# A change to a kernel

A Trainium2 kernel in raw Bass. Each change is traced through the code before it is run; then its result is given, and at the end why.

## The inputs

From the reference program:

~~~python
D_MODEL = 2048
BATCH = 1
SEQ = 256
DEPTH = 1
HEAD_DIM = 128
NSA_HEADS = 8
NSA_KV_HEADS = 2
CMP_LEN = 32
CMP_STRIDE = 16
CMP_HIDDEN = 2 * HEAD_DIM
SEL_BLOCK = 64
SEL_TOP_N = 16
NSA_WINDOW = 512
NSA_Q_CHUNK = 64
SWA_HEADS = 8
SWA_KV_HEADS = 2
SWA_WINDOW = 128
MOBA_HEADS = 8
MOBA_KV_HEADS = 2
MOBA_BLOCK = 256
MOBA_TOP_K = 3
MOBA_Q_CHUNK = 16
BAND_BLOCK = 128
N_BUCKETS = 32
BUCKET_MAX_DIST = 128
TOTAL_HEADS = NSA_HEADS + SWA_HEADS + MOBA_HEADS
N_BRANCHES = 3
MIX_WIDTH = NSA_HEADS * HEAD_DIM
D_FF = 4 * D_MODEL
RMS_EPS = 1e-6
NEG_INF = -1e30
FORCE_SCORE = 1e30
TINY = 1e-30
SPLIT_POINTS = tuple(int(v) for v in np.cumsum(SPLIT_SIZES)[:-1])
D_IN = sum(SPLIT_SIZES)
MEM_LEN = 256
EPS = 1e-6
POOL_WINDOWS = (2, 4, 8, 16)
POOL_GROUP_DIM = D_MODEL // 8
POOL_DIM = POOL_GROUP_DIM * len(POOL_WINDOWS)
HGRN_DK = 128
HGRN_DV = 128
HGRN_HEADS = D_MODEL // 256
HGRN_DIM = HGRN_HEADS * HGRN_DK
MIX_DIM = POOL_DIM + HGRN_DIM
IN_DIM = POOL_DIM + 4 * HGRN_DIM
def setup_inputs(seed=0):
    out = dict(first_inputs(seed))
    for name, value in second_inputs(seed + 1).items():
        if name != "x":
            out[name + "_2"] = value
    return out
def setup_inputs(seed=0):
    import zlib
    import numpy as np
    out = dict(_drawn_inputs(seed))
    spreads = {}
    factors = {'cmp_pos': 2.849,
     'swa_sinks': 8.0,
     'norm_mix': 7.232,
     'pool_scale_2': 3.863,
     'hgrn_norm_2': 8.0,
     'norm_xattn_2': 6.613,
     'norm_mem_2': 4.675,
     'norm_final_2': 7.973,
     'norm_mlp': 3.277,
     'norm_ffn_2': 8.0}
    for name, (base, spread) in spreads.items():
        noise = np.random.default_rng([zlib.crc32(name.encode()), seed]).standard_normal(out[name].shape)
        drawn = base * np.exp(spread * noise) if base else spread * noise
        out[name] = jnp.asarray(drawn.astype(out[name].dtype))
    for name, factor in factors.items():
        out[name] = (out[name] * factor).astype(out[name].dtype)
    return out
~~~

## The kernel

This version passes the check below. Parts that the changes do not touch are left out, as marked.

~~~python
from contextlib import ExitStack, contextmanager
import itertools
import math
import numpy as np
import concourse.bass as bass
from concourse import mybir
from concourse.alu_op_type import AluOpType as ALU
F32 = mybir.dt.float32
F32R = mybir.dt.float32r
U32 = mybir.dt.uint32
I32 = mybir.dt.int32
ACT = mybir.ActivationFunctionType
AX = mybir.AxisListType
ENG = mybir.EngineType
P = 128
D = 2048
S = 256
NH = S // P
DK = D // P
HD = 128
HEADS = 8
KVH = 2
GRP = HEADS // KVH
# ... lines 24 to 26 left out
TINY = 1e-30
N_CMP = (S - 32) // 16 + 1
CMP_LEN = 32
N_EXP = 16
HALF = P // 2
RAW_SLOTS = 8
WIDE_SLOTS = 16
HL_SLOTS = 4
# ... lines 35 to 37 left out
class Count:
    loop = None
    def __init__(self, ctx, nc, name, start=1):
        self.h, self.name, self.n, self.used = ctx.enter_context(nc.semaphore(name)), name, start, 0
        if start:
            nc.gpsimd.sem_inc(self.h, start)
    def now(self):
        if Count.loop and Count.loop[1].get(self.name):
            it, per = Count.loop
            return it * per[self.name] + (self.n + self.used)
        return self.n + self.used
    def inc(self, instruction, by=1):
        instruction.then_inc(self.h, by)
        if Count.loop:
            assert self.name in Count.loop[1], self.name
            self.used += by
        else:
            self.n += by
        return self.now()
def build(nc, a, out):
    ctx = ExitStack()
    with ctx:
        def sb(name, shape, dt=F32):
            return ctx.enter_context(nc.sbuf_tensor(name, shape, dt))
# ... lines 62 to 68 left out
        XH = sb("XH", [P, 32, S], F32R)
        XL = sb("XL", [P, 32, S], F32R)
        X = sb("X", [P, NH, D])
        Y = sb("Y", [P, NH * D])
        IDENT = sb("IDENT", [P, P])
        SWH = sb("SWH", [P, DK * 24], F32R)
        SWL = sb("SWL", [P, DK * 24], F32R)
        GATE = sb("GATE", [P, NH, 24])
        GAIN = sb("GAIN", [P, 6, DK])
        SMALL = sb("SMALL", [P, 512])
# ... lines 79 to 84 left out
        PS = ctx.enter_context(nc.psum_tensor("PS", [P, 8, 512], F32))
        Y3 = Y[:, :].rearrange("p (h n) -> p h n", h=NH)
        def work(name, at, n, *dims):
            assert at + n <= WORK.shape[1], name
            v = WORK[:, at:at + n]
# ... lines 90 to 96 stand in the diff
        XKV = dram("xkv", 2 * D)
        raw_in = [ctx.enter_context(nc.semaphore(f"raw_in{k}")) for k in range(RAW_SLOTS // 2)]
        wide_in = [ctx.enter_context(nc.semaphore(f"wide_in{k}")) for k in range(WIDE_SLOTS // 2)]
        hi_done = ctx.enter_context(nc.semaphore("hi_done"))
        lo_done = ctx.enter_context(nc.semaphore("lo_done"))
        pe_done = ctx.enter_context(nc.semaphore("pe_done"))
        ld = [count(f"ld{i}") for i in range(6)]
# ... lines 104 to 107 left out
        s_act = count("s_act")
        s_dve = count("s_dve")
        s_pool = count("s_pool")
        s_pe = count("s_pe")
        s_tp = count("s_tp")
        s_hi = count("s_hi")
        s_lo = count("s_lo")
        @contextmanager
        def loop(n, per):
            names = {c.name: c for c in counts}
            before = {c.name: c.n for c in counts}
            with nc.Fori(0, n, engines=MAIN) as it:
                Count.loop = (it, per)
                yield it
                Count.loop = None
            bad = {c.name: c.used for c in counts if c.used != per.get(c.name, 0)}
            assert not bad, bad
            for c in counts:
                c.n = before[c.name] + n * c.used
                c.used = 0
        def A(i):
            return s_act.inc(i)
        def V(i):
            return s_dve.inc(i)
        def T(i):
            return s_pe.inc(i)
        def stream_load(plan):
            b = 0
            for passes, tiles in plan:
                def body(it, base, n=2 * len(tiles)):
                    for k, (w, index) in enumerate(tiles):
                        first = base + 2 * k
                        slot = first % RAW_SLOTS
                        sp.wait_ge(lo_done, it * n + (first + 2))
                        src = w[bass.ds(index(it), 1)].rearrange("t p n -> p (t n)")
                        sp.dma_start(RAW[:, slot:slot + 2, :].rearrange("p s n -> p (s n)"), src).then_inc(raw_in[slot // 2], 16)
# ... lines 144 to 151 left out
        def stream_experts(plan, ring):
            b = experts
            for passes, tiles in plan:
                n = 2 * len(tiles)
                assert n % WIDE_SLOTS == 0
                for it in range(passes):
                    for k, (w, index) in enumerate(tiles):
                        slot = (b - experts) % WIDE_SLOTS
                        if b - experts < RAW_SLOTS:
                            sp.wait_ge(lo_done, b + 2)
                        elif b - experts == RAW_SLOTS:
                            sp.wait_ge(pe_done, experts + HL_SLOTS)
                        elif b - experts >= WIDE_SLOTS:
                            sp.wait_ge(lo_done, b + 2 + RAW_SLOTS - WIDE_SLOTS)
                        src = w[index(it)]
                        sp.dma_start(ring[:, slot:slot + 2, :].rearrange("p s n -> p (s n)"), src).then_inc(wide_in[slot // 2], 16)
# ... lines 168 to 173 left out
        at = {"b": 0, "stage": 0, "split_to": experts}
        held = []
        ring = {"now": {"raw": RAW, "in": raw_in, "slots": RAW_SLOTS, "from": 0, "hi": HI, "lo": LO, "pieces": HL_SLOTS, "lead": LEAD}}
        def split(b, it=0, per=0):
# ... lines 178 to 181 left out
            act.wait_ge(r["in"][k // 2], it * (16 * per // r["slots"]) + 16 * ((b - r["from"]) // r["slots"] + 1))
            act.wait_ge(pe_done, it * per + (b + 1 + HL_SLOTS - r["pieces"]))
            act.activation(r["hi"][:, hl, :], r["raw"][:, k, :], ACT.Copy).then_inc(hi_done, 1)
            dve.wait_ge(hi_done, it * per + (b + 1))
            dve.tensor_tensor(r["lo"][:, hl, :], r["raw"][:, k, :], r["hi"][:, hl, :].bitcast(F32), ALU.subtract).then_inc(lo_done, 1)
        class Stage:
# ... lines 188 to 191 left out
            def end(self):
                assert self.k == self.n, (self.k, self.n)
                at["b"] += self.passes * self.n
                at["stage"] += 1
            def gemm(self, blocks, kt0, pair, cols=W512, m=P, lhs=None, hooks={}, ready=None, hold=0, part=None):
# ... lines 197 to 234 left out
        bank_free = [1, 1, 1, 1]
        def transpose_split(src, nk, kt0, gain=None, banks=(4, 5, 6, 7), j0=0):
# ... lines 237 to 311 left out
        def square_sums(src, ready=None):
# ... lines 313 to 324 left out
        def normalize(src, ready=None):
# ... lines 326 to 328 left out
        SUMS = SMALL[:, 448:464].rearrange("p (w h c) -> p w h c", w=2, h=2)
# ... lines 330 to 371 left out
        def store(pair, ready, slot, dst, func=ACT.Copy):
# ... lines 373 to 377 left out
        def add_to_x(pair, ready, cols):
            dve.wait_ge(pe_done, ready)
            ev[pair].inc(dve.tensor_tensor(X[:, :, cols], pair_ap(pair), X[:, :, cols], ALU.add))
        def cols_of(t, c, n=W512):
            return t[:, :, bass.ds(c, n)].rearrange("h p n -> p h n")
# ... lines 383 to 395 left out
        def small_split(n):
            act.wait_ge(sw[2].h, sw[2].now())
            act.wait_ge(s_pe.h, s_pe.now())
# ... lines 399 to 401 left out
        def small_gemm(n, t, kt0=0):
            pe.wait_ge(s_dve.h, t)
            for i in range(4):
                pe.wait_ge(s_lo.h, bank_free[i])
# ... lines 406 to 411 left out
            act.wait_ge(s_pe.h, T(mm))
            pe.wait_ge(s_act.h, A(act.activation(SMALL[0:n, 192:448], PS[0:n, 7, 0:S], ACT.Copy)))
# ... lines 414 to 416 left out
        def fence():
            marks = [A(act.drain()), V(dve.drain()), T(pe.drain())]
# ... lines 419 to 422 left out
        for h in range(NH):
            sp.dma_start(X[:, h, :], a["x"][0, h * P:(h + 1) * P, :]).then_inc(ld[1].h, 16)
            ld[1].n += 16
        dve.sem_inc(lo_done, RAW_SLOTS)
        pe.sem_inc(pe_done, HL_SLOTS)
# ... lines 428 to 434 left out
        BIAS = work("bias", 2048, 24 * 256, 24)
# ... lines 436 to 438 left out
        def bias_table():
            pe.wait_ge(sw[0].h, sw[0].now())
            t = T(pe.matmul(PS[0:24, 3, :], REL, OH, start=True, stop=True))
            dve.wait_ge(s_pe.h, t)
# ... lines 443 to 454 left out
        store(0, s.gemm(8, 0, 0, hooks=hooks1, ready=ready1), 0, cols_of(PROJ, 0))
        s.end()
        t = small_gemm(24, small_split(24))
        act.wait_ge(s_pe.h, t)
        A(act.activation(GATE[:, :, :].rearrange("p h n -> p (h n)"), PS[:, 7, 0:48], ACT.Sigmoid))
        for passes, c0 in ((2, 512), (3, 2560)):
            with loop(passes, {"ev0": 1, "ev1": 1, "st0": 16, "st1": 16}) as it:
                s = Stage(it)
                for u in range(2):
                    store(u, s.gemm(8, 0, u), u, cols_of(PROJ, it * 1024 + (c0 + u * 512)))
            s.end()
        all_stored()
        KT = work("kT", 8192, 256)
# ... lines 468 to 477 stand in the diff
        dve.wait_ge(sw[1].h, sw[1].now())
        gate_cols = [0]
        def gate_unit(pair, hooks, base=0, it=None):
            s = Stage(0 if it is None else it)
            r = s.gemm(8, 0, pair, hooks=hooks)
            store(pair, r, pair, cols_of(SGATE, gate_cols[0] if it is None else it * 512 + gate_cols[0]), ACT.Sigmoid)
            return s
# ... lines 485 to 491 stand in the diff
        NC2 = 2 * N_CMP
        pe_done_of = {}
        act.wait_ge(s_dve.h, s_dve.now())
        for w in range(2):
            ld[4].inc(act.dma_start(POS[:, w, :], a["cmp_pos"][w]), 16)
# ... lines 497 to 503 left out
        def compress_in(w):
# ... lines 505 to 509 left out
            dve.wait_ge(s_pe.h, t)
# ... lines 511 to 514 left out
            for g in range(KVH):
                for q in range(2):
                    src = KTC[:, g * S + 16 * q:g * S + 16 * q + 240].rearrange("p (c r) -> p r c", r=16)
# ... lines 518 to 531 left out
        for w in range(2):
# ... lines 533 to 537 left out
            act.wait_ge(pe_done, pe_done_of[w])
            ev[1 + w].inc(act.activation(HC[0:NC2, :] if w == 0 else Y[0:NC2, 1792:2048], PS[0:NC2, 2 + 2 * w, 0:256],
                                         ACT.Gelu_apprx_tanh))
        def compress_T(w):
# ... lines 542 to 546 left out
            dve.wait_ge(s_pe.h, t)
            V(dve.tensor_copy(HCT[:, :, 0:NC2], PS[:, 7, 0:64].rearrange("p (k c) -> p k c", k=2)[:, :, 0:NC2]))
        def compress_out(w):
            pe.wait_ge(s_dve.h, s_dve.now())
            if w == 0:
# ... lines 552 to 554 left out
                dve.wait_ge(s_pe.h, t)
                V(dve.tensor_copy(KC[:, :, 0:N_CMP], PS[:, 6, 0:NC2].rearrange("p (g c) -> p g c", g=2)))
            else:
                for g in range(KVH):
                    for k in range(2):
                        mm = pe.matmul(PS[0:N_CMP, 6, g * P:(g + 1) * P], HCT[:, k, g * N_CMP:(g + 1) * N_CMP],
                                       W2[:, 1, k, :], start=k == 0, stop=k == 1)
                t = T(mm)
                dve.wait_ge(s_pe.h, t)
                V(dve.tensor_copy(VC[0:N_CMP, :, :], PS[0:N_CMP, 6, 0:256].rearrange("p (g c) -> p g c", g=2)))
# ... lines 565 to 572 stand in the diff
            dve.memset(SMALL[:, 64:304], NEG)
            dve.drain()
            n0 = 7
            dve.tensor_copy(cb4[:, 0, :, 0:n0], BIAS[:, 0:HEADS, P + 31:P + 31 + 16 * (n0 - 1) + 1:16])
            dve.tensor_copy(cb4[:, 1, :, :], BIAS[:, 0:HEADS, 31:31 + 16 * (N_CMP - 1) + 1:16])
# ... lines 578 to 580 left out
        def cmp_load(g):
            act.wait_ge(s_pe.h, s_pe.now())
            ld[1].inc(act.dma_start(AQ, cols_of(PROJ, 512 * g)), 16)
        def cmp_q(g):
# ... lines 585 to 591 left out
            act.wait_ge(s_pe.h, t)
            A(act.activation(CQT[:, 4 * g:4 * g + 4, :].rearrange("p i n -> p (i n)"),
                             PS[:, 4:6, :].rearrange("p a n -> p (a n)"), ACT.Copy))
        def cmp_logits():
# ... lines 596 to 603 left out
            dve.wait_ge(s_pe.h, t)
# ... lines 605 to 611 left out
        def cmp_softmax():
# ... lines 613 to 618 left out
            dve.drain()
            dve.tensor_scalar(CR, CR, TINY, None, ALU.max)
            dve.drain()
            dve.reciprocal(CR, CR)
            dve.drain()
# ... lines 624 to 820 stand in the diff
                act.wait_ge(s_dve.h, s_dve.now())
                for m in range(3):
                    ld[2].inc(act.dma_start(GS[:, m, :].rearrange("p (h n) -> p h n", h=2),
                                            cols_of(SGATE, it * 1024 + (m * D + cc * 512))), 16)
                gl = ld[2].now()
# ... lines 826 to 832 stand in the diff
                    g3, t3 = (v[:, m, :].rearrange("p (h n) -> p h n", h=2) for v in (GS, TM))
                    if m == 0:
                        ev[m].inc(dve.tensor_tensor(y, pair_ap(m), g3, ALU.mult))
                        dve.drain()
# ... lines 837 to 842 left out
        def project_add(of_y=False):
            s = Stage()
            hooks, ready = {}, None
            if of_y:
                lead, hooks, ready = first_unit(None)
# ... lines 848 to 860 left out
        def down(s, pairs=(1, 2, 1, 2), kt0=16, after=None):
            pe.wait_ge(s_lo.h, state["hidden"])
# ... lines 863 to 867 left out
        HB = work("hb", 0, 1024, 2)
        SG = work("sg", 1024, 1024)
        def relu_square(r):
            act.wait_ge(pe_done, r)
            act.wait_ge(s_tp.h, s_tp.now())
# ... lines 873 to 875 left out
        def hidden_T(t):
            pe.wait_ge(s_act.h, t)
            bank_free[2] = bank_free[3] = s_lo.now()
            act.wait_ge(pe_done, down_done())
# ... lines 880 to 882 left out
        def norm_first(gain, src=None, then={}):
            fence()
            factors_of_x(src is not None)
            lead, hooks, ready = first_unit(gain, scaled=(X, R1ST) if src is None else (src, R2ND), then=then)
            lead()
            return dict(hooks=hooks, ready=ready)
        FG = work("fg", 8192, 2048)
        first = norm_first(GAIN[:, 1, :])
# ... lines 891 to 906 left out
        down(s, after=lambda c: column_sums(c, FG))
        s.end()
        MEM = work("mem", 2048, 4096, 2)
        def x_normed(q):
            c = slice(q * 256, (q + 1) * 256)
            for h in range(NH):
                ins = dve.scalar_tensor_tensor(out=X[:, h, c], in0=X[:, h, c], scalar=R1ST[:, h:h + 1], in1=FG[:, c],
# ... lines 914 to 918 left out
        def mem_norm():
            for e in (act, dve):
                e.wait_ge(s_tp.h, s_tp.now())
# ... lines 922 to 927 left out
        beside = {q: (lambda q=q: x_normed(q)) for q in range(7)}
        beside[7] = lambda: (x_normed(7), mem_norm())
        first = norm_first(GAIN[:, 2, :], Y3, beside)
        s = Stage()
        store(0, s.gemm(8, 0, 0, **first), 0, cols_of(PROJ2, 0))
        store(1, s.gemm(8, 0, 1, hooks={2 + j: (lambda j=j: mem_T(j)) for j in range(4)}), 1, cols_of(PROJ2, 512))
# ... lines 934 to 944 left out
        for dst, src in ((PU, cols_of(PROJ2, 0, 1024)), (BAND, a["band"].rearrange("g (h p) n -> p g h n", p=P)),
                         (PW, a["pool_w_2"][0].rearrange("g (k p) n -> p g k n", p=P)), (PSC, a["pool_scale_2"]),
                         (MASK, a["levels"].rearrange("l p n -> p l n")), (L2, a["hgrn_lb_logits_2"]),
                         (HG, a["hgrn_norm_2"][0].partition_broadcast(P))):
# ... lines 949 to 994 left out
        store(0, s.gemm(8, 0, 0, hooks={c: (lambda c=c: pool_mean(c)) for c in range(8)}), 0, cols_of(PROJ2, 4096))
# ... lines 996 to 998 left out
        store(1, s.gemm(8, 0, 1, hooks=mix), 1, cols_of(PROJ2, 4608))
# ... lines 1000 to 1011 left out
        SC = work("sc", 5120, 1536, 4)
# ... lines 1013 to 1020 left out
            def loads():
                act.wait_ge(s_pe.h, s_pe.now())
                ld[1].inc(act.dma_start(VV, cols_of(PROJ2, g * 512 + 3072)), 16)
                if g == 0:
                    hgrn_load(1)
            def transposes():
                pe.wait_ge(ld[1].h, q_gates if g == 0 else ld[1].now())
                pe.wait_ge(s_dve.h, s_dve.now())
                pe.wait_ge(m_mixL.h, m_mixL.now())
                pe.wait_ge(s_lo.h, s_lo.now())
                for src, bank in zip(GATES[g], (4, 6)):
                    for i in range(4):
                        for h in range(NH):
                            mm = pe.transpose(PS[:, bank + i // 2, (i % 2) * S + h * P:(i % 2) * S + h * P + P],
                                              src[:, h, i * P:(i + 1) * P], IDENT[:, :])
                act.wait_ge(s_pe.h, T(mm))
                A(act.activation(EE[0], q_ps, ACT.Sigmoid))
                A(act.activation(KK, f_ps, ACT.Sigmoid, scale=-1.0))
                A(act.activation(AA, f_ps, ACT.Sigmoid))
# ... lines 1040 to 1184 left out
        MO = work("mo", 8192, 1024, 2)
# ... lines 1186 to 1214 left out
            def transposes():
                pe.wait_ge(*state["query"])
                pe.wait_ge(m_kv[u % 2].h, 32 * (u // 2 + 1))
                pe.wait_ge(m_head.h, u)
                pe.wait_ge(s_lo.h, s_lo.now())
                for src, bank in ((MK[u % 2], 6), (MQ, 4)):
                    for i in range(4):
                        for h in range(NH):
                            mm = pe.transpose(PS[:, bank + i // 2, (i % 2) * S + h * P:(i % 2) * S + h * P + P],
                                              src[:, h, i * P:(i + 1) * P], IDENT[:, :])
                m_kqT.inc(mm)
                act.wait_ge(m_kqT.h, u + 1)
                act.wait_ge(m_score.h, u)
                m_qT.inc(act.activation(MQT.rearrange("p i n -> p (i n)"), PS[:, 4:6, :].rearrange("p a n -> p (a n)"), ACT.Copy))
                dve.wait_ge(m_kqT.h, u + 1)
                m_kT.inc(dve.tensor_copy(MKT.rearrange("p i n -> p (i n)"), PS[:, 6:8, :].rearrange("p a n -> p (a n)")))
# ... lines 1231 to 1247 left out
            def probs_T():
                pe.wait_ge(m_exp.h, u + 1)
                for k in range(2):
                    for h in range(NH):
                        mm = pe.transpose(PS[:, 7, k * S + h * P:k * S + h * P + P], MP[:, h, k * P:(k + 1) * P], IDENT[:, :])
                act.wait_ge(m_pT.h, m_pT.inc(mm))
                act.wait_ge(m_value.h, u)
                m_pTc.inc(act.activation(MPT.rearrange("p k n -> p (k n)"), PS[:, 7, :], ACT.Copy))
            def values():
                pe.wait_ge(m_pTc.h, u + 1)
                for h in range(NH):
                    for k in range(2):
                        mm = pe.matmul(PS[:, 4 + h, :], MPT[:, k, h * P:(h + 1) * P], MV[u % 2][:, k, :], start=k == 0, stop=k == 1)
                dve.wait_ge(m_exp.h, u + 1)
                dve.reciprocal(M3, M2)
                dve.drain()
                dve.wait_ge(m_value.h, m_value.inc(mm))
                dve.wait_ge(s_tp.h, s_tp.now())
                for h in range(NH):
                    ins = dve.tensor_scalar(MO[:, h, :], PS[:, 4 + h, :], M3[:, h:h + 1], None, ALU.mult)
                m_head.inc(ins)
            def result():
                pe.wait_ge(m_head.h, u + 1)
                bank_free[:] = [s_lo.now()] * 4
                state["hidden", u] = transpose_split(MO, 4, 16 + 4 * u, banks=(6, 7))
                if u + 2 < heads:
                    kv_load(u + 2)
            return query, {2: transposes, 3: scores, 5: probs_T, 6: values}, result
        def add_head(u, hooks={}, after=None):
# ... lines 1277 to 1284 left out
        TRI, ONES, IOTA = (Y[:, c:c + P] for c in (2304, 2432, 2560))
# ... lines 1286 to 1339 left out
        extra, result = norm_first(GAIN[:, 3, :]), None
# ... lines 1341 to 1363 left out
        mm = router_part(3)
# ... lines 1365 to 1377 left out
        FG = sb("FINAL", [P, 2048])[:, :]
        stream_experts(plan[-2:], WIDE)
        COMB = GATE[:, :, 0:16]
# ... lines 1381 to 1464 left out
        XS = pair_memory.enter_context(nc.sbuf_tensor("XS", [P, DK, 256], F32))
# ... lines 1466 to 1640 left out
        def scatter(n, after=None):
# ... lines 1642 to 1656 left out
        with nc.If(full == 0):
# ... lines 1658 to 1662 left out
            for c in (0, 3, 1, 2):
                t = slice(c * 512, (c + 1) * 512)
                for h in range(NH):
                    o, r = X[:, h, t], R1ST[:, h:h + 1]
                    if c < 2:
                        ins = act.activation(o, o, ACT.Copy, scale=r)
                    elif c == 2:
                        ins = dve.tensor_scalar(o, o, r, None, ALU.mult)
                    else:
                        ins = dve.scalar_tensor_tensor(out=o, in0=o, scalar=r, in1=FG[:, t], op0=ALU.mult, op1=ALU.mult)
                if c < 2:
                    sp.wait_ge(s_act.h, A(ins))
                else:
                    sp.wait_ge(s_dve.h, V(ins))
                st[0].inc(sp.dma_start(out[0, :, t].rearrange("(h p) n -> p h n", p=P), X[:, :, t]), 16)
        pair_memory.close()
        with ExitStack() as dense_memory:
            HB = dense_memory.enter_context(nc.sbuf_tensor("HB", [P, NH, 512], F32))[:, :, :]
            SG = dense_memory.enter_context(nc.sbuf_tensor("SG", [P, 1024], F32))[:, :]
            HI2, LO2 = (dense_memory.enter_context(nc.sbuf_tensor(n, [P, 2, BLK], F32R)) for n in ("HI2", "LO2"))
            def expert_hidden(e, gate, up):
                act.wait_ge(pe_done, gate[1])
# ... lines 1685 to 1690 left out
                dve.wait_ge(pe_done, up[1])
                dve.wait_ge(s_tp.h, s_tp.now())
                for h in range(NH):
                    ins = dve.scalar_tensor_tensor(out=HB[:, h, :], in0=pair_ap(up[0])[:, h, :], scalar=COMB[:, h, bass.ds(e, 1)],
# ... lines 1695 to 1697 left out
            def expert_T(t, kt0):
                pe.wait_ge(s_dve.h, t)
                bank_free[0] = bank_free[1] = s_lo.now()
                act.wait_ge(pe_done, down_done())
                state["hidden"] = transpose_split(HB, 4, kt0, banks=(4, 5))
            def dense_pair(s, it):
# ... lines 1704 to 1711 left out
                pe.wait_ge(s_lo.h, state["hidden"])
                for c in range(4):
                    add_to_x(c % 2, s.gemm(4, 0, c % 2), slice(c * 512, (c + 1) * 512))
            with nc.Else():
# ... lines 1716 to 1724 left out
                lead, hooks, ready = first_unit(GAIN[:, 5, :], 16, scaled=(X, R1ST))
# ... lines 1726 to 1728 left out
                pe.wait_ge(s_lo.h, ready[7])
# ... lines 1730 to 1743 left out
                for q in range(4):
                    c = slice(q * 512, (q + 1) * 512)
                    for h in range(NH):
                        ins = dve.scalar_tensor_tensor(out=X[:, h, c], in0=X[:, h, c], scalar=R1ST[:, h:h + 1], in1=FG[:, c],
                                                       op0=ALU.mult, op1=ALU.mult)
                    act.wait_ge(s_dve.h, V(ins))
# ... lines 1750 to 1753 left out
def make_plan(a):
    plan = []
    def unit(w, group, per=0, tall=D // W512, at=0):
        return [(a[w], lambda it, j=j: it * (per * tall) + (at + group * tall + j)) for j in range(tall)]
    def rows(w, r0, tall, per=1):
        return [(a[w], lambda it, c=c: it * per + (c * tall + r0)) for c in range(4)]
# ... lines 1760 to 1766 stand in the diff
    for group in (0, 2):
        plan.append((1, sum((unit("w_branch", group + u, 0, 2, 8 * m) for u in range(2) for m in range(3)), [])))
    def square(w):
        plan.append((1, unit(w, 0) + unit(w, 1)))
        plan.append((1, unit(w, 2) + unit(w, 3)))
# ... lines 1772 to 1785 left out
    for passes, first in ((N_EXP // 2 - 1, 0), (1, N_EXP // 2 - 1)):
# ... lines 1787 to 1822 left out
LAYOUT.update({w: tiled for w in ("w_in", "w_branch", "w_out", "w_mlp_in", "w_mlp_out", "w_in_2", "xattn_wkv", "w_out_2",
                                  "xattn_wq_2", "xattn_wo_2", "w_gate_2", "w_up_2", "w_down_2")})
LAYOUT["cmp_w1"] = lambda w: tiled(w, 1024, 256)
LAYOUT["cmp_pos"] = lambda v: np.asarray(v)[0].transpose(0, 2, 1)
def kernel(**inputs):
# ... lines 1828 to 1832 left out
    w_in = np.asarray(inputs["w_in"])[0]
# ... lines 1834 to 1845 left out
~~~

## The check

Each version is built for the chip and then run in the instruction-level simulator with its race detector on. The run must end, and the outputs must be finite and agree with the reference within bounds. A version can fail by a data race, a semaphore race, a deadlock, NaN or inf, wrong values, a read of memory that it has not written, or a refusal by the build. The simulator fills memory that was never written with NaN and refuses most reads of bytes that still belong to an earlier tile.

## Change 1, to the kernel above

~~~diff
--- before.py
+++ after.py
@@ -90,7 +90,6 @@
             return v.rearrange("p (a b) -> p a b", a=dims[0]) if dims else v
         def dram(name, cols):
             return nc.dram_tensor(name, (NH, P, cols), F32, kind="Internal").ap()
-        BROUT = dram("branches", 3072)
         BTAB = nc.dram_tensor("btab", (24, 384), F32, kind="Internal").ap()
         BROWS = nc.dram_tensor("brows", (P, 24, 384), F32, kind="Internal").ap()
         PROJ, SGATE, PROJ2 = dram("proj", 5632), dram("sgate", 3 * D), dram("proj2", 5120)
@@ -468,10 +467,7 @@
         AQ = work("aq", 8448, 1024, 2)
         AK = work("ak", 9472, 256, 2)
         AV = work("av", 9728, 256, 2)
-        OA = AQ
         LG = Y[:, 0:1536].rearrange("p (i n) -> p i n", i=4)
-        PT = Y[:, 1536:3072].rearrange("p (i n) -> p i n", i=4)
-        QT = Y[:, 3072:4096].rearrange("p (i n) -> p i n", i=4)
         SINK, MX, NM, RS, RI, ES = (SMALL[:, 8 * i:8 * i + 8] for i in range(6))
         ld[0].inc(act.dma_start(SINK, a["swa_sinks"].rearrange("a n -> (a n)").partition_broadcast(P)), 16)
         dve.wait_ge(ld[0].h, ld[0].now())
@@ -485,7 +481,7 @@
         POS = Y[:, 0:64].rearrange("p (w l) -> p w l", w=2)
         W2 = Y[:, 64:576].rearrange("p (w k n) -> p w k n", w=2, k=2)
         KC = Y[:, 576:576 + 32].rearrange("p (g c) -> p g c", g=2)
-        VC = Y[:, 608:608 + 256].rearrange("p (g d) -> p g d", g=2)
+        VC = work("vc", 9984, 256, 2)
         HC = Y[:, 864:864 + 256]
         HCT = Y[:, 1120:1120 + 64].rearrange("p (k c) -> p k c", k=2)
         KTC = work("ktc", 8192, 256 + 256)
@@ -565,8 +561,9 @@
         CQT = Y[:, 2048:4096].rearrange("p (i n) -> p i n", i=8)
         CL = Y[:, 1184:1184 + 240]
         CM = Y[:, 1424:1424 + 240]
-        CPT = work("cpt", 9472, 512, 2)
         CR = SMALL[:, 304:320]
+        CP = SMALL[:, 64:304]
+        state = {}
         cl4, cm4, cb4 = (v.rearrange("p (h i c) -> p h i c", h=2, i=8) for v in (CL, CM, SMALL[:, 64:304]))
         cl3, cm3 = (v.rearrange("p (i c) -> p i c", i=16) for v in (CL, CM))
         def cmp_bias():
@@ -624,197 +621,227 @@
             gates = GATE[:, :, :].rearrange("p h (i b) -> p h i b", b=3)
             dve.tensor_tensor(CR.rearrange("p (h i) -> p h i", h=2), CR.rearrange("p (h i) -> p h i", h=2), gates[:, :, :, 0], ALU.mult)
             dve.drain()
-            V(dve.tensor_tensor(cl3, cl3, CR.unsqueeze(2).to_broadcast([P, 16, N_CMP]), ALU.mult))
-        def cmp_pT(i0):
-            pe.wait_ge(s_dve.h, s_dve.now())
-            pe.wait_ge(s_act.h, s_act.now())
-            for i in range(2):
-                for h in range(NH):
-                    o = (h * HEADS + i0 + i) * N_CMP
-                    mm = pe.transpose(PS[0:N_CMP, 6, (i * 2 + h) * P:(i * 2 + h + 1) * P], CL[:, o:o + N_CMP], IDENT[:, :])
-            t = T(mm)
-            act.wait_ge(s_pe.h, t)
-            A(act.activation(CPT[0:N_CMP, :, :].rearrange("p i n -> p (i n)"), PS[0:N_CMP, 6, :], ACT.Copy))
-        def cmp_pv(i0):
-            pe.wait_ge(s_act.h, s_act.now())
-            for i in range(2):
-                for h in range(NH):
-                    c = (i0 + i) % GRP
-                    mm = pe.matmul(PS[:, 4 + h, c * P:c * P + P], CPT[0:N_CMP, i, h * P:h * P + P],
-                                   VC[0:N_CMP, i0 // GRP, :], start=True, stop=True)
-            t = T(mm)
-            if i0 % GRP == 2:
-                dve.wait_ge(s_pe.h, t)
-                t = V(dve.tensor_copy(OA[:, :, :], PS[:, 4:6, :]))
-                act.wait_ge(s_dve.h, t)
-                ld[2].inc(act.dma_start(cols_of(BROUT, 512 * (i0 // GRP)), OA), 16)
-                act.wait_ge(ld[2].h, ld[2].now())
+            state["cmp"] = V(dve.tensor_tensor(CP.rearrange("p (i c) -> p i c", i=16), cl3, CR.unsqueeze(2).to_broadcast([P, 16, N_CMP]),
+                                               ALU.mult))
         hk = {0: [lambda: compress_T(0), lambda: cmp_load(0)], 1: [lambda: compress_out(0), cmp_bias], 2: [lambda: compress_T(1)],
               3: [lambda: compress_out(1), lambda: cmp_q(0)], 4: [lambda: cmp_load(1)], 6: [lambda: cmp_q(1)], 7: [cmp_logits]}
         def both(hk):
             return {k: (lambda v=v: [f() for f in v]) for k, v in hk.items()}
         gate_unit(0, both(hk)).end()
         gate_cols[0] += 512
-        hk = {0: [cmp_softmax], 2: [lambda: cmp_pT(0)], 3: [lambda: cmp_pv(0)], 4: [lambda: cmp_pT(2)], 5: [lambda: cmp_pv(2)],
-              6: [lambda: cmp_pT(4)], 7: [lambda: cmp_pv(4)]}
-        gate_unit(1, both(hk)).end()
-        gate_cols[0] += 512
-        hk = {0: [lambda: cmp_pT(6)], 1: [lambda: cmp_pv(6)]}
-        gate_unit(0, both(hk)).end()
-        gate_cols[0] += 512
-        def attention(q0, k0, v0, head0, sink, gate, out0, accumulate, slot):
-            per = {"ld1": 48, "s_pe": 4, "s_act": 4, "s_dve": 5, "ev0": 1, "st0": 16, "ld2": 16 * (accumulate + (slot is None))}
-            if slot is not None:
-                per.update(s_tp=2, s_hi=2, s_lo=2)
-            with loop(KVH, per) as g:
-                def loads():
-                    act.wait_ge(s_pe.h, s_pe.now())
-                    act.wait_ge(s_dve.h, s_dve.now())
-                    if slot is not None:
-                        act.wait_ge(s_tp.h, s_tp.now())
-                    act.wait_ge(ld[2].h, ld[2].now())
-                    ld[1].inc(act.dma_start(AQ, cols_of(PROJ, g * 512 + q0)), 16)
-                    ld[1].inc(act.dma_start(AK, cols_of(PROJ, g * P + k0, P)), 16)
-                    ld[1].inc(act.dma_start(AV, cols_of(PROJ, g * P + v0, P)), 16)
-                def transposes():
-                    pe.wait_ge(s_dve.h, s_dve.now())
-                    pe.wait_ge(ld[1].h, ld[1].now())
-                    if slot is not None:
-                        pe.wait_ge(s_lo.h, s_lo.now())
+        nsa_kv = [tuple(XH[:, 24 + 4 * v + n, :].rearrange("p (h n) -> p h n", h=2).bitcast(F32) for v in range(2)) for n in range(4)]
+        early = tuple(work(f"early{c}", c, n, 2) for c, n in ((2048, 1024), (3072, 256), (3328, 256)))
+        late = tuple(work(f"late{c}", c, n, 2) for c, n in ((4096, 1024), (5120, 256), (5376, 256)))
+        beside = tuple(XL[:, k0:k1, :].rearrange("p a b -> p (a b)").rearrange("p (h n) -> p h n", h=2).bitcast(F32)
+                       for k0, k1 in ((24, 28), (28, 29), (29, 30)))
+        wide_qkv = [beside, early, (AQ, AK, AV), late]
+        PT = [v.rearrange("p (i n) -> p i n", i=4) for v in (work("pt", 8448, 1536), Y[:, 1536:3072])]
+        QT = Y[:, 3072:4096].rearrange("p (i n) -> p i n", i=4)
+        CPT = work("cpt0", 1024, 512), work("cpt1", 1536, 512)
+        OT = work("ot", 2048, 2048).rearrange("p (g h i n) -> p g h i n", g=2, h=2, i=4)
+        a_nsa = Count(ctx, nc, "a_nsa", 0)
+        a_wide = [Count(ctx, nc, f"a_wide{k}", 0) for k in range(4)]
+        a_T = Count(ctx, nc, "a_T", 0)
+        a_q = Count(ctx, nc, "a_q", 0)
+        a_k = Count(ctx, nc, "a_k", 0)
+        a_logit = Count(ctx, nc, "a_logit", 0)
+        a_max = Count(ctx, nc, "a_max", 0)
+        a_exp = Count(ctx, nc, "a_exp", 0)
+        a_cmpT = Count(ctx, nc, "a_cmpT", 0)
+        a_cmp = Count(ctx, nc, "a_cmp", 0)
+        a_prob = Count(ctx, nc, "a_prob", 0)
+        a_probT = Count(ctx, nc, "a_probT", 0)
+        a_pTa = Count(ctx, nc, "a_pTa", 0)
+        a_pTd = Count(ctx, nc, "a_pTd", 0)
+        a_value = Count(ctx, nc, "a_value", 0)
+        a_high = Count(ctx, nc, "a_high", 0)
+        a_done = Count(ctx, nc, "a_done", 0)
+        def nsa_load():
+            for n, (k0, v0) in enumerate(((1536, 1792), (2048, 2304)) * 2):
+                for dst, c in zip(nsa_kv[n], (k0, v0)):
+                    a_nsa.inc(act.dma_start(dst, cols_of(PROJ, n // 2 * P + c, P)), 16)
+        def wide_load(k):
+            q0, k0, v0 = ((2560, 3584, 3840), (4096, 5120, 5376))[k // 2]
+            if k in (1, 3):
+                act.wait_ge(a_max.h, 4 if k == 1 else 6)
+            if k == 2:
+                act.wait_ge(a_value.h, 5)
+            g = k % 2
+            for dst, c, n in zip(wide_qkv[k], (g * 512 + q0, g * P + k0, g * P + v0), (512, P, P)):
+                a_wide[k].inc(act.dma_start(dst, cols_of(PROJ, c, n)), 16)
+        def attend(n):
+            nsa = n < 4
+            g = n // 2 if nsa else n % 2
+            head0, gate, sink = (g * GRP, 1 + n % 2, False) if nsa else (8 + 8 * (n // 2 - 2) + g * GRP, 0, n < 6)
+            first, last = not nsa or n % 2 == 0, not nsa or n % 2 == 1
+            kk, vv = nsa_kv[n] if nsa else wide_qkv[n - 4][1:]
+            qt = CQT[:, 4 * g:4 * g + 4, :] if nsa else QT
+            pt = PT[0] if nsa else PT[1]
+            def transposes():
+                if nsa:
+                    pe.wait_ge(a_nsa.h, 128)
+                    pe.wait_ge(s_act.h, state["ready"][0])
+                    pe.wait_ge(s_dve.h, state["ready"][1])
+                else:
+                    pe.wait_ge(a_wide[n - 4].h, 48)
                     for i in range(GRP):
                         for h in range(NH):
                             pe.transpose(PS[:, 4 + i // 2, (i % 2) * S + h * P:(i % 2) * S + h * P + P],
-                                         AQ[:, h, i * P:(i + 1) * P], IDENT[:, :])
-                    for h in range(NH):
-                        mm = pe.transpose(PS[:, 6, h * P:h * P + P], AK[:, h, :], IDENT[:, :])
-                    t = T(mm)
-                    act.wait_ge(s_pe.h, t)
-                    dve.wait_ge(s_pe.h, t)
-                    A(act.activation(QT.rearrange("p i n -> p (i n)"), PS[:, 4:6, :].rearrange("p a n -> p (a n)"), ACT.Copy))
-                    V(dve.tensor_copy(KT[:, 0:S], PS[:, 6, 0:S]))
-                    if accumulate:
-                        ld[2].inc(act.dma_start(OA, cols_of(BROUT, g * 512 + out0)), 16)
-                def logits():
-                    pe.wait_ge(s_act.h, s_act.now())
-                    pe.wait_ge(s_dve.h, s_dve.now())
-                    for i in range(GRP):
-                        pe.matmul(PS[:, 4 + i, 0:P], QT[:, i, 0:P], KT[:, 0:P], start=True, stop=True)
-                        mm = pe.matmul(PS[:, 4 + i, P:3 * P], QT[:, i, P:S], KT[:, 0:S], start=True, stop=True)
-                    t = T(mm)
-                    dve.wait_ge(s_pe.h, t)
-                    hb = BIAS[:, bass.ds(g * GRP + head0, GRP), :]
-                    dve.scalar_tensor_tensor(out=LG[:, :, P:3 * P], in0=PS[:, 4:8, P:3 * P], scalar=HD ** -0.5,
-                                             in1=hb, op0=ALU.mult, op1=ALU.add)
-                    dve.scalar_tensor_tensor(out=LG[:, :, 0:P], in0=PS[:, 4:8, 0:P], scalar=HD ** -0.5,
-                                             in1=hb[:, :, P:S], op0=ALU.mult, op1=ALU.add)
+                                         wide_qkv[n - 4][0][:, h, i * P:(i + 1) * P], IDENT[:, :])
+                for h in range(NH):
+                    mm = pe.transpose(PS[:, 6, h * P:h * P + P], kk[:, h, :], IDENT[:, :])
+                a_T.inc(mm)
+                if not nsa:
+                    act.wait_ge(a_T.h, n + 1)
+                    a_q.inc(act.activation(QT.rearrange("p i n -> p (i n)"), PS[:, 4:6, :].rearrange("p a n -> p (a n)"), ACT.Copy))
+                dve.wait_ge(a_T.h, n + 1)
+                a_k.inc(dve.tensor_copy(KT[:, 0:S], PS[:, 6, 0:S]))
+            def logits():
+                pe.wait_ge(a_k.h, n + 1)
+                if not nsa:
+                    pe.wait_ge(a_q.h, n - 3)
+                for i in range(GRP):
+                    pe.matmul(PS[:, 4 + i, 0:P], qt[:, i, 0:P], KT[:, 0:P], start=True, stop=True)
+                    mm = pe.matmul(PS[:, 4 + i, P:3 * P], qt[:, i, P:S], KT[:, 0:S], start=True, stop=True)
+                dve.wait_ge(a_logit.h, a_logit.inc(mm))
+                dve.wait_ge(a_probT.h, n)
+                hb = BIAS[:, head0:head0 + GRP, :]
+                dve.scalar_tensor_tensor(out=LG[:, :, P:3 * P], in0=PS[:, 4:8, P:3 * P], scalar=HD ** -0.5,
+                                         in1=hb, op0=ALU.mult, op1=ALU.add)
+                dve.scalar_tensor_tensor(out=LG[:, :, 0:P], in0=PS[:, 4:8, 0:P], scalar=HD ** -0.5,
+                                         in1=hb[:, :, P:S], op0=ALU.mult, op1=ALU.add)
+                dve.drain()
+                dve.tensor_reduce(MX[:, 4:8], LG[:, :, P:3 * P], AX.X, ALU.max)
+                dve.tensor_reduce(MX[:, 0:4], LG[:, :, 0:P], AX.X, ALU.max)
+                dve.drain()
+                if sink:
+                    sk = SINK[:, g * GRP:(g + 1) * GRP].unsqueeze(1).to_broadcast([P, 2, 4])
+                    mx2, es2 = (v.rearrange("p (h i) -> p h i", h=2) for v in (MX, ES))
+                    dve.tensor_tensor(mx2, mx2, sk, ALU.max)
                     dve.drain()
-                    dve.tensor_reduce(MX[:, 4:8], LG[:, :, P:3 * P], AX.X, ALU.max)
-                    dve.tensor_reduce(MX[:, 0:4], LG[:, :, 0:P], AX.X, ALU.max)
-                    dve.drain()
-                    if sink:
-                        sk = SINK[:, bass.ds(g * GRP, GRP)].unsqueeze(1).to_broadcast([P, 2, 4])
-                        mx2, es2 = (v.rearrange("p (h i) -> p h i", h=2) for v in (MX, ES))
-                        dve.tensor_tensor(mx2, mx2, sk, ALU.max)
-                        dve.drain()
-                        dve.tensor_tensor(es2, sk, mx2, ALU.subtract)
-                    V(dve.tensor_scalar(NM, MX, -1.0, None, ALU.mult))
-                def exps(h):
-                    act.wait_ge(s_dve.h, s_dve.now())
-                    for i in range(GRP):
-                        v = LG[:, i, 0:P] if h == 0 else LG[:, i, P:3 * P]
-                        c = h * GRP + i
-                        act.activation(v, v, ACT.Exp, bias=NM[:, c:c + 1], accum_out=RS[:, c:c + 1])
-                    if h == 0:
-                        return
+                    dve.tensor_tensor(es2, sk, mx2, ALU.subtract)
+                a_max.inc(dve.tensor_scalar(NM, MX, -1.0, None, ALU.mult))
+            def exps(h):
+                if h == 0:
+                    act.wait_ge(a_max.h, n + 1)
+                for i in range(GRP):
+                    v = LG[:, i, 0:P] if h == 0 else LG[:, i, P:3 * P]
+                    c = h * GRP + i
+                    act.activation(v, v, ACT.Exp, bias=NM[:, c:c + 1], accum_out=RS[:, c:c + 1])
+                if h:
                     if sink:
                         act.activation(ES, ES, ACT.Exp)
-                    A(act.drain())
-                def probs_T():
-                    pe.wait_ge(s_act.h, s_act.now())
-                    dve.wait_ge(s_act.h, s_act.now())
+                    a_exp.inc(act.drain())
+            def compressed_T():
+                pe.wait_ge(s_dve.h, state["cmp"])
+                pe.wait_ge(a_max.h, n + 1)
+                for h in range(NH):
                     for i in range(GRP):
-                        for j in range(3):
-                            mm = pe.transpose(PS[:, 4 + i, j * P:(j + 1) * P], LG[:, i, j * P:(j + 1) * P], IDENT[:, :])
-                    t = T(mm)
-                    if sink:
-                        dve.tensor_tensor(RS, RS, ES, ALU.add)
-                        dve.drain()
-                    dve.tensor_scalar(RS, RS, TINY, None, ALU.max)
+                        o = (h * HEADS + g * GRP + i) * N_CMP
+                        mm = pe.transpose(PS[0:N_CMP, 4 + h, i * P:(i + 1) * P], CP[:, o:o + N_CMP], IDENT[:, :])
+                act.wait_ge(a_cmpT.h, a_cmpT.inc(mm))
+                act.wait_ge(a_value.h, n)
+                for h in range(NH):
+                    ins = act.activation(CPT[h][0:N_CMP, :], PS[0:N_CMP, 4 + h, :], ACT.Copy)
+                a_cmp.inc(ins)
+            def probs():
+                dve.wait_ge(a_exp.h, n + 1)
+                if sink:
+                    dve.tensor_tensor(RS, RS, ES, ALU.add)
                     dve.drain()
-                    dve.reciprocal(RI, RS)
+                dve.tensor_scalar(RS, RS, TINY, None, ALU.max)
+                dve.drain()
+                dve.reciprocal(RI, RS)
+                dve.drain()
+                if gate:
+                    ri2 = RI.rearrange("p (h i) -> p h i", h=2)
+                    gates = GATE[:, :, :].rearrange("p h (i b) -> p h i b", b=3)[:, :, g * GRP:(g + 1) * GRP, gate]
+                    dve.tensor_tensor(ri2, ri2, gates, ALU.mult)
                     dve.drain()
-                    ri2 = RI.rearrange("p (h i) -> p h i", h=2)
-                    if gate:
-                        dve.tensor_tensor(ri2, ri2, GATE[:, :, :].rearrange("p h (i b) -> p h i b", b=3)[:, :, bass.ds(g * GRP, GRP), gate], ALU.mult)
-                        dve.drain()
-                    act.wait_ge(s_pe.h, t)
-                    dve.wait_ge(s_pe.h, t)
-                    A(act.activation(PT[:, 0:2, :], PS[:, 4:6, 0:3 * P], ACT.Copy))
-                    V(dve.tensor_copy(PT[:, 2:4, :], PS[:, 6:8, 0:3 * P]))
-                def values():
-                    pe.wait_ge(s_act.h, s_act.now())
-                    pe.wait_ge(s_dve.h, s_dve.now())
-                    for i in range(GRP):
-                        c = slice(i * P, (i + 1) * P)
-                        pe.matmul(PS[:, 4, c], PT[:, i, 0:P], AV[:, 0, :], start=True, stop=True)
-                        pe.matmul(PS[:, 5, c], PT[:, i, P:2 * P], AV[:, 0, :], start=True, stop=False)
-                        mm = pe.matmul(PS[:, 5, c], PT[:, i, 2 * P:3 * P], AV[:, 1, :], start=False, stop=True)
-                    t = T(mm)
-                    dve.wait_ge(s_pe.h, t)
-                    if accumulate:
-                        dve.wait_ge(ld[2].h, ld[2].now())
+                dve.tensor_tensor(LG[:, :, 0:P], LG[:, :, 0:P], RI[:, 0:GRP].unsqueeze(2).to_broadcast([P, GRP, P]), ALU.mult)
+                a_prob.inc(dve.tensor_tensor(LG[:, :, P:3 * P], LG[:, :, P:3 * P], RI[:, GRP:2 * GRP].unsqueeze(2).to_broadcast([P, GRP, S]),
+                                             ALU.mult))
+            def probs_T():
+                pe.wait_ge(a_prob.h, n + 1)
+                if nsa:
+                    pe.wait_ge(a_cmp.h, n // 2 + 1)
+                for i in range(GRP):
+                    for j in range(3):
+                        mm = pe.transpose(PS[:, 4 + i, j * P:(j + 1) * P], LG[:, i, j * P:(j + 1) * P], IDENT[:, :])
+                a_probT.inc(mm)
+                act.wait_ge(a_probT.h, n + 1)
+                dve.wait_ge(a_probT.h, n + 1)
+                for e in (act, dve):
+                    e.wait_ge(a_value.h, n)
+                a_pTa.inc(act.activation(pt[:, 0:2, :], PS[:, 4:6, 0:3 * P], ACT.Copy))
+                a_pTd.inc(dve.tensor_copy(pt[:, 2:4, :], PS[:, 6:8, 0:3 * P]))
+            def values():
+                pe.wait_ge(a_pTa.h, n + 1)
+                pe.wait_ge(a_pTd.h, n + 1)
+                pe.wait_ge(a_done.h, n // 2 if nsa else n - 2)
+                o = [PS[:, 2 + h, :] for h in range(NH)]
+                if nsa and first:
                     for h in range(NH):
-                        dst = OA[:, h, :].rearrange("p (i n) -> p i n", i=GRP)
-                        src = PS[:, 4 + h, :].rearrange("p (i n) -> p i n", i=GRP)
-                        r = RI[:, h * GRP:h * GRP + GRP].unsqueeze(2).to_broadcast([P, GRP, P])
-                        if accumulate:
-                            lg = Y[:, h * 512:h * 512 + 512].rearrange("p (i n) -> p i n", i=GRP)
-                            dve.tensor_tensor(lg, src, r, ALU.mult)
-                            dve.drain()
-                            dve.tensor_tensor(dst, dst, lg, ALU.add)
-                        else:
-                            dve.tensor_tensor(dst, src, r, ALU.mult)
-                    V(dve.drain())
-                def result():
-                    if slot is None:
-                        act.wait_ge(s_dve.h, s_dve.now())
-                        ld[2].inc(act.dma_start(cols_of(BROUT, g * 512 + out0), OA), 16)
-                        A(act.drain())
-                        V(dve.drain())
-                        return
-                    pe.wait_ge(s_dve.h, s_dve.now())
-                    bank_free[:] = [s_lo.now()] * 4
-                    transpose_split(OA, 4, g * 4 + slot, banks=(6, 7))
-                    V(dve.drain())
-                    A(act.drain())
-                loads()
-                s = gate_unit(0, {1: transposes, 2: logits, 4: lambda: exps(0), 5: lambda: exps(1), 6: probs_T, 7: values}, it=g)
-                result()
-            s.end()
-            gate_cols[0] += 1024
-            bank_free[:] = [s_lo.now()] * 4
-        attention(0, 1536, 1792, 0, False, 1, 0, True, None)
-        attention(0, 2048, 2304, 0, False, 2, 0, True, 16)
-        attention(2560, 3584, 3840, 8, True, 0, 1024, False, 24)
-        attention(4096, 5120, 5376, 16, False, 0, 2048, False, None)
+                        pe.matmul(o[h], VC[0:N_CMP, g, :], CPT[h][0:N_CMP, :], start=True, stop=False)
+                fresh = not nsa
+                pe.matmul(o[0], vv[:, 0, :], pt[:, :, 0:P], start=fresh, stop=last)
+                pe.matmul(o[1], vv[:, 0, :], pt[:, :, P:2 * P], start=fresh, stop=False)
+                a_value.inc(pe.matmul(o[1], vv[:, 1, :], pt[:, :, 2 * P:3 * P], start=False, stop=last))
+            def finish():
+                if not last:
+                    return
+                act.wait_ge(a_value.h, n + 1)
+                for h in range(NH):
+                    o = PS[:, 2 + h, :].rearrange("p (i n) -> p i n", i=GRP)
+                    c = slice(h * P, (h + 1) * P)
+                    if n >= 6:
+                        ins = act.activation(OT[:, g, h, :, :], o, ACT.Copy)
+                        continue
+                    kt = (16 if nsa else 24) + 4 * g
+                    a_high.inc(act.activation(XH[:, kt:kt + 4, c], o, ACT.Copy))
+                    dve.wait_ge(a_high.h, a_high.now())
+                    ins = dve.tensor_tensor(XL[:, kt:kt + 4, c], o, XH[:, kt:kt + 4, c].bitcast(F32), ALU.subtract)
+                a_done.inc(ins)
+            hooks = {0: [transposes], 1: [logits], 3: [lambda: exps(0)], 4: [lambda: exps(1)], 5: [probs], 6: [probs_T], 7: [values]}
+            if nsa and first:
+                hooks[4] = [compressed_T] + hooks[4]
+            return hooks, finish
+        nsa_load()
+        state["ready"] = s_act.now(), s_dve.now()
+        finish = None
+        for n in range(10):
+            hk = {}
+            if n < 8:
+                hk, following = attend(n)
+            else:
+                following = None
+            if n == 0:
+                hk[0] = [cmp_softmax] + hk[0]
+            if 2 <= n < 7:
+                hk.setdefault(2, [])
+                if n in (2, 4, 5, 6):
+                    hk[2].append(lambda k={2: 0, 4: 1, 5: 2, 6: 3}[n]: wide_load(k))
+            if finish:
+                hk[0] = [finish] + hk.get(0, [])
+            gate_unit(0, both(hk)).end()
+            gate_cols[0] += 512
+            finish = following
+        h_read = at["b"] + HL_SLOTS
         for e in (act, dve):
-            for x in (s_act, s_dve, s_pe):
-                e.wait_ge(x.h, x.now())
-        act.wait_ge(ld[2].h, ld[2].now())
+            e.wait_ge(pe_done, h_read)
+        for g in range(KVH):
+            for h in range(NH):
+                c = slice(h * P, (h + 1) * P)
+                act.wait_ge(a_done.h, 6)
+                s_hi.inc(act.activation(XH[:, 4 * g:4 * g + 4, c], OT[:, g, h, :, :], ACT.Copy))
+                dve.wait_ge(s_hi.h, s_hi.now())
+                state["third"] = s_lo.inc(dve.tensor_tensor(XL[:, 4 * g:4 * g + 4, c], OT[:, g, h, :, :],
+                                                            XH[:, 4 * g:4 * g + 4, c].bitcast(F32), ALU.subtract))
         all_stored()
-        OB = work("ob", 6144, 2048, 2)
-        ld[1].inc(act.dma_start(OB, cols_of(BROUT, 2048, 1024)), 16)
-        def third_branch():
-            pe.wait_ge(ld[1].h, ld[1].now())
-            pe.wait_ge(s_dve.h, s_dve.now())
-            bank_free[:] = [s_lo.now()] * 4
-            for e in (act, dve):
-                e.wait_ge(pe_done, h_read)
-            state["third"] = transpose_split(OB, 8, 0, banks=(6, 7))
+        act.wait_ge(s_lo.h, state["third"])
+        pe.wait_ge(a_done.h, 6)
         GS = work("gs", 0, 3072, 3)
         TM = work("tm", 3072, 3072, 3)
-        state = {}
-        h_read = at["b"] + HL_SLOTS
         for it in range(2):
             s = Stage()
             for cc in range(2):
@@ -826,7 +853,7 @@
                 for m in range(3):
                     if it + cc == 0 and m == 2:
                         pe.wait_ge(s_lo.h, state["third"])
-                    r = s.gemm(4, (16, 24, 0)[m], m, hooks={0: third_branch} if it + cc + m == 0 else {})
+                    r = s.gemm(4, (16, 24, 0)[m], m)
                     dve.wait_ge(pe_done, r)
                     dve.wait_ge(ld[2].h, gl)
                     y = Y3[:, :, it * 1024 + cc * 512:it * 1024 + cc * 512 + 512]
@@ -1760,7 +1787,7 @@
     plan.append((1, unit("w_in", 0)))
     plan.append((2, unit("w_in", 1, 2) + unit("w_in", 2, 2)))
     plan.append((3, unit("w_in", 5, 2) + unit("w_in", 6, 2)))
-    merge = [(1, unit("w_in", 11 + u)) for u in range(4)] + [(2, unit("w_in", 15 + 2 * u, 1)) for u in range(4)]
+    merge = [(1, unit("w_in", 11 + u)) for u in range(12)]
     plan.append(merge[0])
     plan += [(1, [(a["cmp_w1"], lambda it, n=4 * w + j: n) for j in range(4)]) for w in range(2)]
     plan += merge[1:]
~~~

### Trace

1. Hunks in order.
 - `BROUT` goes, and so do `OA` and the old `PT`/`QT`.
 - `VC` moves to WORK 9984..10240. `CP` is SMALL 64..304. `state` is created earlier.
 - `cmp_pT`, `cmp_pv` and the looped `attention` give way to `attend(n)`, n = 0..7, hung on ten `gate_unit(0, ...)` calls, with banks 2..7 and the new `a_*` semaphores.
 - `OT` replaces `OB`; the third branch is split directly into XH/XL 0..7.
 - The merge gemm loses its hook. `merge` becomes twelve one-pass units.

2. Does the plan match the units? Old groups: 11..14, then 15+2u with two passes stepping 1, so 15..22. New groups: 11..22. One unit belongs to `merge[0]`, one runs with the compress hooks and ten run in the loop: twelve. Ten advances of 512 after the two earlier columns reach 6144 = 3·D, the SGATE width. Consistent.

3. WORK map. BIAS is 2048..8192, 256 per head.
 - `early` 2048..3584 covers heads 0..5 and `late` 4096..5632 covers heads 8..13. Are these biases still needed? Load 1 follows `act.wait_ge(a_max.h, 4 ...`, after logits 0..3 (heads 0..7). Load 3 waits for 6, after n = 4, 5 (heads 8..15). n = 6, 7 read heads 16..23 at 6144..8192, untouched.
 - `OT` 2048..4096 is first written in `finish(6)` behind a_value ≥ 7, and `early` was last read by values(5), the sixth increment.
 - `PT[0]` 8448..9984 shares AQ/AK/AV. Load 2 waits a_value ≥ 5, and PT[0] is last read by values(3), the fourth.
 - `VC` ends at 10240, which `FG = work("fg", 8192, 2048)` also reaches, so the bound holds.
 - `CPT` sits at 1024..2048. The lines of `store` are left out; BIAS beginning at 2048 and two slots of 1024 columns suggest this is slot 1, unused now that every new unit uses slot 0.

4. Y map. LG 0..1536 overwrites W2, KC, HCT and CL at logits(0). KC and W2 were read by PE before the DVE waited on `cmp_logits`. CL is last read by the product into CP, and the DVE writes LG only after waiting for `a_logit`, which PE posts after waiting for `a_k`, an increment on a later DVE copy. VC was the one live tensor there and has moved. CQT 2048..4096 is read through logits(3); QT and PT[1] overwrite it only at n = 4, after a_T ≥ 5, which PE issues after logits(3), and the Trainium skill's TensorE page says matmuls complete in program order.

5. CP overlays the bias `cb4`. It is written at the end of `cmp_softmax`, after the drains. PE reads it behind `state["cmp"]`, set in hook 0 and used in hook 4 of the same unit. It survives to n = 2, since the visible hooks write only SMALL 0..48 and 304..320.

6. XH/XL. `nsa_kv` takes XH 24..31, `beside` XL 24..29. Does the compress gemm still read them? ACT queued `act.wait_ge(pe_done, pe_done_of[w])` for both w before these DMAs. finish(1) and finish(3) write 16..23. finish(4) writes 24..27 behind a_value ≥ 5, after q, k and v of n = 4 and all nsa keys were read. finish(5) writes 28..31 behind 6. The gate gemm reads XH 0..15 only, and tiles 0..7 are replaced after `e.wait_ge(pe_done, h_read)`, which counts every block emitted.

7. DMA counts. `a_nsa`: 8 × 16 = 128, waited in full. Each `a_wide[k]`: 3 × 16 = 48, waited in full on its own semaphore. No partial count is used.

8. a_done by hand: finish(1) → 1, finish(3) → 2, finish(4) → 3, finish(5) → 4 (DVE), finish(6) → 5, finish(7) → 6 (ACT). values wait n//2 for nsa: 0, 0, 1, 1; then 2, 3, 4, 5. Each required finish sits in hook 0 of an earlier or the same unit, ahead of hook 7. Can an ACT increment stand in for a DVE one? finish(6) waits a_value ≥ 7, which PE posts only after seeing a_done ≥ 4, so no.

9. Deadlock elsewhere: logits waits a_probT ≥ n (probs_T(n−1)). compressed_T waits a_max ≥ n+1 from hook 1 and its ACT copy a_value ≥ n (0 and 2). probs_T waits a_cmp ≥ n//2+1: 1, 1, 2, 2, posted at n = 0 and 2. Wide loads in hook 2 wait on increments from earlier units. Every wait points backwards in emission order.

10. PSUM banks 4..7. Transposes of n follow values(n−1), where PE waited a_pTa and a_pTd, so both copies are over. ACT copies banks 4,5 while DVE copies 6,7. compressed_T takes 4,5 after a_max, when DVE has finished reading logits; probs_T follows a_cmp. At n = 0 bank 6 is guarded by `state["ready"]`, taken before `cmp_softmax` runs. Does that cover the DVE's read of the compressed logits? Lines 605 to 618 are left out, so their last increment and bank cannot be seen; bank 7 or a V there closes it, and nothing printed contradicts it.

11. Banks 2,3. All units use pair 0 (banks 0,1), so sums live undisturbed across units. values(0), and values(2) for the second group, opens each bank with one 512-column `start=True`; every later matmul of the group, values(1) or values(3) included, has start=False. No second start clears `has_written` within a group. For n ≥ 4, `fresh` opens. In `finish`, ACT reads bank 2, DVE waits a_high, then reads bank 2 while ACT is on 3; no collision.

12. Values. PT is [key, i, q]; lhsT = v gives [d, (i q)], the layout XH wants, replacing the transpose. Normalisation and gate now multiply LG before transposing, with a drain after each RI write. Gate 1 goes with 1536/1792 and gate 2 with 2048/2304; sinks apply to n = 4, 5. Compressed probabilities carry gate 0. The sums agree with the removed accumulation.

13. Legality. Moving operand `pt[:, :, 0:P]` is 4 × 128 strided columns into 512 fp32, one bank. The subtractions take one PSUM input each. Whether the builder minds a 3-D moving AP against a 2-D output is not stated by the Trainium skill; the element counts match.

14. Merge entry. Removed waits covered s_act/s_dve/s_pe; replacements are `act.wait_ge(s_lo.h, state["third"])` ahead of the GS load over OT, and `pe.wait_ge(a_done.h, 6)` ahead of reading XH 16..31 and reusing banks 2,3. PE waits `third` before m = 2. OT is written by ACT and re-read after its own a_done ≥ 6; DVE reads follow s_hi. Of TM only slot 0 (3072..4096) overlaps OT, and it is not used: with m == 0 the product goes to y. The stale lower `bank_free` is harmless, because PE already waited on the last readers of 4..7.

15. Weighing: no fault appears in the printed lines. The riskiest access is `early`/`late` over live BIAS, closed by `act.wait_ge(a_max.h, 4 if k == 1 else 6)`. Residual doubt lies in the unseen compressed-logit bank and the staging slot. The forecast is a pass.

Verdict before the run: it passes the check (chance of passing: 77 in 100).

### Result

The version passed the check.

## Why change 1 passed

A near version deadlocked:

~~~text
DeadlockException: Deadlock detected!
simulate(): machine quiescent with 8 timeline(s) still parked — deadlock:
  The program has branches, so an instruction said to be still to come may never run.
  Core 0: PE is stuck at I-2925 (EventSemaphore, just before kernel.py:692): a_nsa (Sem138) is 128 and must be >= 256. Everything found on this core that adds to it has run; ACT I-2889 (DMACopy, kernel.py:662) is the last in program order.
  Core 0: ACT is stuck at I-2968 (Activation, kernel.py:183): pe_done (Sem114) is 125 and must be >= 126. PE I-2947 (Matmult, kernel.py:222) would add 1, but comes 14 instructions after I-2925, where PE is stuck; 494 more instructions would add to it.
[cut]
~~~

From that version to this one:

~~~diff
--- before.py
+++ after.py
@@ -680,5 +680,5 @@
             def transposes():
                 if nsa:
-                    pe.wait_ge(a_nsa.h, 256)
+                    pe.wait_ge(a_nsa.h, 128)
                     pe.wait_ge(s_act.h, state["ready"][0])
                     pe.wait_ge(s_dve.h, state["ready"][1])
~~~

The rule comes from the code and the message: a wait threshold must not exceed what the program ever adds to the semaphore. `a_nsa = Count(ctx, nc, "a_nsa", 0)` starts at zero. `nsa_load()` runs once, four values of n with two DMAs each, each passing 16: 8 × 16 = 128. `pe.wait_ge(a_nsa.h, 128)` asks for exactly that sum, so it can be met, and it also means that all eight key and value loads have landed, since every increment is needed.

The near version differs only there, asking for 256. Its message shows `a_nsa` at 128 and says that everything found that adds to it has run, ACT I-2889 being the last in program order. PE stops at I-2925. ACT I-2968 is then stuck one short on `pe_done` (125 of 126), because the matmul I-2947 that would add 1 comes behind the stuck PE wait. Thus the ACT stall follows from the PE one.

The other new counters also balance: each `a_wide[k]` receives 3 × 16 = 48 and is waited at 48, and `a_done` ends at 6, the largest value waited for.

The trace in hindsight. Step 7 decided it: eight loads of 16 make 128, "waited in full", which is the count the near version got wrong. Steps 8 and 9 did the same for `a_done` and the remaining waits. 

Step 3 placed CPT clear of the store staging by a guess, since the lines of `store` are left out. Step 10 left the bank and last increment of the compressed logits open, lines 605 to 618 being unseen. Step 13 left open whether the builder takes the strided moving operand. The pass settles all three for the build and the simulator only; no chip run is shown (not run).

To carry over. When a rewrite replaces running counts by literal semaphore thresholds, multiply out the loads by their increment and compare with each literal: too high hangs, and too low lets a read start before all its DMAs have landed.
